# A change to a kernel

A Trainium2 kernel in Tile. Each change is traced through the code before it is run; then its result is given, and at the end why.

## The inputs

From the reference program:

~~~python
D_MODEL = 1024
BATCH = 1
SEQ = 256
DEPTH = 2
CHUNK = 64
Q_BLOCK = 128
D_RNN = 1024
N_RNN_BLOCKS = 8
RNN_BLOCK = D_RNN // N_RNN_BLOCKS
CONV_WIDTH = 4
LRU_C = 8.0
N_HEADS = 16
HEAD_DIM = 64
D_ATTN = N_HEADS * HEAD_DIM
D_FF = 2816
EPS = 1e-6
N_BRANCH = 2
OFF_LRU_X = 0
OFF_LRU_G = OFF_LRU_X + D_RNN
OFF_Q = OFF_LRU_G + D_RNN
OFF_K = OFF_Q + D_ATTN
OFF_V = OFF_K + D_ATTN
OFF_F = OFF_V + D_ATTN
OFF_GATE = OFF_F + N_HEADS
D_IN = OFF_GATE + N_BRANCH * D_MODEL
kernel_name = "hybrid_rglru_fox_macaron_encoder"
_drawn_inputs = setup_inputs
def setup_inputs(seed: int = 0) -> dict:
    key = jax.random.key(seed)
    ks = jax.random.split(key, 24)
    L, D, F = DEPTH, D_MODEL, D_FF
    nrm = lambda k, shape, fan_in: jax.random.normal(k, shape, jnp.float32) * (fan_in ** -0.5)
    gain = lambda k, shape: 1.0 + 0.02 * jax.random.normal(k, shape, jnp.float32)
    small = lambda k, shape: 0.01 * jax.random.normal(k, shape, jnp.float32)
    u = jax.random.uniform(ks[13], (L, D_RNN), jnp.float32, 0.9, 0.999)
    a0 = u ** (1.0 / LRU_C)
    lam = jnp.log(a0) - jnp.log1p(-a0)
    return {
        "x": jax.random.normal(ks[0], (BATCH, SEQ, D), jnp.float32),
        "g_ffn1": gain(ks[1], (L, D)),
        "w_up1": nrm(ks[2], (L, D, 2 * F), D),
        "w_down1": nrm(ks[3], (L, F, D), F),
        "g_mix": gain(ks[4], (L, D)),
        "w_in": nrm(ks[5], (L, D, D_IN), D),
        "b_gate": small(ks[6], (L, N_BRANCH * D)),
        "conv_w": nrm(ks[7], (L, CONV_WIDTH, D_RNN), CONV_WIDTH),
        "conv_b": small(ks[8], (L, D_RNN)),
        "w_a": nrm(ks[9], (L, N_RNN_BLOCKS, RNN_BLOCK, RNN_BLOCK), RNN_BLOCK),
        "b_a": small(ks[10], (L, D_RNN)),
        "w_x": nrm(ks[11], (L, N_RNN_BLOCKS, RNN_BLOCK, RNN_BLOCK), RNN_BLOCK),
        "b_x": small(ks[12], (L, D_RNN)),
        "lam": lam,
        "g_q": gain(ks[14], (L, HEAD_DIM)),
        "g_k": gain(ks[15], (L, HEAD_DIM)),
        "b_forget": jax.random.uniform(ks[16], (L, N_HEADS), jnp.float32, 1.0, 6.0),
        "w_lru_out": nrm(ks[17], (L, D_RNN, D), D_RNN),
        "w_attn_out": nrm(ks[18], (L, D_ATTN, D), D_ATTN),
        "w_o": nrm(ks[19], (L, D, D), D),
        "g_ffn2": gain(ks[20], (L, D)),
        "w_up2": nrm(ks[21], (L, D, 2 * F), D),
        "w_down2": nrm(ks[22], (L, F, D), F),
    }
def setup_inputs(seed=0):
    import zlib
    import numpy as np
    out = dict(_drawn_inputs(seed))
    spreads = {}
    factors = {'g_ffn1': 4.358,
     'g_mix': 5.119,
     'b_gate': 8.0,
     'conv_b': 2.969,
     'b_a': 8.0,
     'b_x': 8.0,
     'g_q': 8.0,
     'g_k': 8.0,
     'g_ffn2': 5.22}
    for name, (base, spread) in spreads.items():
        noise = np.random.default_rng([zlib.crc32(name.encode()), seed]).standard_normal(out[name].shape)
        drawn = base * np.exp(spread * noise) if base else spread * noise
        out[name] = __import__('jax').numpy.asarray(drawn.astype(out[name].dtype))
    for name, factor in factors.items():
        out[name] = (out[name] * factor).astype(out[name].dtype)
    return out
~~~

## The kernel

This version passes the check below. Parts that the changes do not touch are left out, as marked.

~~~python
from contextlib import ExitStack
import concourse.bass as bass
import concourse.tile as tile
from concourse import mybir
from concourse._compat import with_exitstack
from concourse.masks import make_identity
F32 = mybir.dt.float32
F32R = mybir.dt.float32r
U16 = mybir.dt.uint16
AF = mybir.ActivationFunctionType
ALU = mybir.AluOpType
AX = mybir.AxisListType
P = 128
D = 1024
KD = D // P
T = 256
NT = T // P
L = 2
FF = 2816
H = 16
DH = 64
EPS = 1e-6
OFF_LX, OFF_LG, OFF_Q, OFF_K, OFF_V, OFF_F = 0, 1024, 2048, 3072, 4096, 5120
OFF_GA = OFF_F + H
OFF_GB = OFF_GA + D
BIG = 1e30
FMAX = 3.0e38
RING = 6
RAW = 5
NSLOT = 12
NNAT = 4
NTMP = 3
NLIVE = 2
LEAD = 3
SLACK = 2.5
IDLE = 1.6
HSTEP = 3.0
LATE = 1.0
LAT = 0.3
LSIG = 2.6
POW = 2.3
SUMWAIT = 2.0
WARM0 = 10
WARM1 = 8
class Chain:
    def __init__(self, gen, ready, eng, bg, late):
        self.gen, self.ready, self.eng, self.bg, self.late = gen, ready, eng, bg, late
        self.over = False
        self.wait = None
class Rec:
    def __init__(self):
        self.user, self.free = None, False
class Sched:
    def __init__(self):
        self.t = {"p": 0.0, "a": 0.0, "d": 0.0, "g": 0.0}
        self.chains = []
        self.cur = None
        self.split = None
        self.table = "silu"
    @property
    def now(self):
        return self.t["p"]
    def use(self, eng, cost, dep=0.0):
        self.t[eng] = max(self.t[eng], dep, self.now) + cost
        return self.t[eng] + (LAT if eng != "p" else 0.0)
    def func(self, table):
        if table != self.table:
            self.table = table
            self.t["a"] = max(self.t["a"], self.now) + 1.3
    def busy(self, eng):
        return self.t[eng] - self.now
    def add(self, gen, ready=0.0, eng="p", bg=False, late=0.0):
        c = Chain(gen, ready, eng, bg, late)
        self.chains.append(c)
        return c
    def step(self, c, force=False):
        if force and c.wait is not None:
            self.need(c.wait)
        up, self.cur = self.cur, c
        c.wait = None
        try:
            r = next(c.gen)
            if isinstance(r, tuple):
                c.ready, c.eng = r
            else:
                c.wait = r
        except StopIteration:
            c.over = True
            self.chains.remove(c)
        self.cur = up
    def may(self, c):
        if c.wait is not None:
            if not c.wait.over:
                return False
            c.ready, c.wait = self.now - c.late, None
        if c.eng == "p":
            return c.ready + c.late <= self.now
        if c.bg and self.busy(c.eng) > SLACK:
            return False
        return c.ready <= max(self.now, self.t[c.eng]) + 0.05
    def hook(self):
        self.split(LEAD, None)
        for bg in (False, True):
            for c in list(self.chains):
                n = 0
                while c.bg == bg and not c.over and n < 6 and self.may(c):
                    self.step(c)
                    n += 1
        self.split(RING + 1, IDLE)
    def need(self, c):
        while not c.over:
            if c.wait is None:
                self.t["p"] = max(self.now, c.ready if c.eng == "p" else 0.0)
            self.step(c, True)
    def claim(self, ring, n):
        if len(ring) >= n:
            old = ring.pop(0)
            while not old.free:
                assert old.user is not None and old.user is not self.cur
                self.step(old.user, True)
        r = Rec()
        r.user = self.cur
        ring.append(r)
        return r
def act_c(n, ap=0):
    return 0.11 + 0.000833 * n + 0.093 * ap
def dve_c(n):
    return 0.09 + 0.00104 * n
# ... lines 129 to 135 left out
):
    nc = tc.nc
    S = Sched()
    const = ctx.enter_context(tc.tile_pool(name="const", bufs=1))
    raw_p = ctx.enter_context(tc.tile_pool(name="raw", bufs=RAW))
    whi_p = ctx.enter_context(tc.tile_pool(name="whi", bufs=RING))
    wlo_p = ctx.enter_context(tc.tile_pool(name="wlo", bufs=RING))
    slot_p = ctx.enter_context(tc.tile_pool(name="slot", bufs=1))
    nat_p = ctx.enter_context(tc.tile_pool(name="nat", bufs=NNAT))
    tmp_p = ctx.enter_context(tc.tile_pool(name="tmp", bufs=NTMP))
    att_p = ctx.enter_context(tc.tile_pool(name="att", bufs=NLIVE))
    sm_p = ctx.enter_context(tc.tile_pool(name="sm", bufs=2))
    dram = ctx.enter_context(tc.tile_pool(name="dram", bufs=1, space=bass.MemoryType.DRAM))
    ps_x = ctx.enter_context(tc.tile_pool(name="ps_x", bufs=2, space=bass.MemoryType.PSUM))
    ps_y = ctx.enter_context(tc.tile_pool(name="ps_y", bufs=2, space=bass.MemoryType.PSUM))
    ps_z = ctx.enter_context(tc.tile_pool(name="ps_z", bufs=4, space=bass.MemoryType.PSUM))
    cnt = [0]
    def nm(s):
        cnt[0] += 1
        return f"{s}_{cnt[0]}"
    def new(pool, shape, tag, dt=F32):
        return pool.tile(shape, dt, tag=tag, name=nm(tag))
    nat_ring, z_ring, y_ring, x_ring, tmp_ring = [], [], [], [], []
    held = [None]
    def new_nat(n=512):
        r = S.claim(nat_ring, NNAT)
        return new(nat_p, [P, n], "nat"), r
    def new_tmp(shape=None):
        r = S.claim(tmp_ring, NTMP)
        return new(tmp_p, shape or [P, 512], "tmp"), r
    def bank(pool, tag):
        return pool.tile([P, 512], F32, tag=tag, name=nm(tag))
    def ybank():
        r = S.claim(y_ring, 2)
        return bank(ps_y, "y"), r
    def zbank():
        r = S.claim(z_ring, 4)
        return bank(ps_z, "z"), r
    free_slots = list(range(NSLOT))
    def slot(shape, dt=F32):
        i = free_slots.pop(0)
        t = slot_p.tile(shape, dt, tag=f"s{i}", name=nm(f"s{i}"))
        return [t, i]
    def free(s):
        free_slots.append(s[1])
        s[0] = None
    def f32(ap):
        return ap.bitcast(F32)
    def bc(ap, n):
        return ap.unsqueeze(2).to_broadcast([ap.shape[0], ap.shape[1], n])
    hcs = []
    def plan(w, r0, c0, nk, ncol):
        hcs.append((w[r0:r0 + nk * P, c0:c0 + ncol].rearrange("(k p) n -> p k n", p=P), nk, ncol))
    def plan_block(w, c0, ncol=512):
        nk = 1024 // ncol
        for i in range(KD // nk):
            plan(w, i * nk * P, c0, nk, ncol)
    def plan_group(w, c0):
        for hf in range(2):
            plan_block(w, c0 + 512 * hf)
    CH = [(c * 512, min(512, FF - c * 512)) for c in range(6)]
    def plan_down(w, c):
        r0, n = CH[c]
        for hf in range(2):
            for i in range(n // 256):
                plan(w, r0 + 256 * i, hf * 512, 2, 512)
    def plan_ffn(wu, wd):
        for c, (f0, n) in enumerate(CH):
            plan_block(wu, f0, n)
            plan_block(wu, FF + f0, n)
            if c == 5:
                for hf in range(2):
                    for i in range(2):
                        plan(wd, CH[4][0] + 256 * i, hf * 512, 2, 512)
                    plan(wd, CH[5][0], hf * 512, 2, 512)
            elif c:
                plan_down(wd, c - 1)
# ... lines 213 to 229 left out
    NHC = len(hcs)
    raws = {}
    his = {}
    ready = {}
    used = [0] * NHC
    nxt = {"dma": 0, "hi": 0, "lo": 0, "pos": 0}
    def emit_dma(cuts=1):
        i = nxt["dma"]
        if i >= NHC:
            return
        nxt["dma"] += 1
        src, nk, ncol = hcs[i]
        t = new(raw_p, [P, nk, ncol], "raw")
        for c in range(cuts):
            ks = slice(c * nk // cuts, (c + 1) * nk // cuts)
            nc.sync.dma_start(out=t[:, ks], in_=src[:, ks])
        raws[i] = t
    def copy_any(out_, in_, n, dep, fast=False):
        a = max(S.t["a"], dep, S.now) + act_c(n)
        d = max(S.t["d"], dep, S.now) + dve_c(n if not fast else n // 2)
        if d < a:
            nc.vector.tensor_copy(out_, in_)
            S.t["d"] = d
        else:
            nc.scalar.copy(out_, in_)
            S.t["a"] = a
        return min(a, d) + LAT
    def can_hi():
        i = nxt["hi"]
        return i < NHC and i in raws and (i < RING or used[i - RING] == NT)
    def emit_hi():
        i = nxt["hi"]
        nxt["hi"] += 1
        _, nk, ncol = hcs[i]
        hi = new(whi_p, [P, nk, ncol], "whi", F32R)
        nc.scalar.copy(hi, raws[i])
        his[i] = hi, S.use("a", act_c(1024))
    def emit_lo():
        i = nxt["lo"]
        nxt["lo"] += 1
        _, nk, ncol = hcs[i]
        hi, end = his.pop(i)
        lo = new(wlo_p, [P, nk, ncol], "wlo", F32R)
        nc.vector.tensor_tensor(out=lo, in0=raws.pop(i), in1=f32(hi), op=ALU.subtract)
        S.use("d", dve_c(1024), end)
        ready[i] = (hi, lo)
        emit_dma()
    def split(lead, idle):
        if nxt["pos"] < 3:
            lead = 1
        if can_hi() and nxt["hi"] - nxt["pos"] <= lead and (idle is None or S.busy("a") < idle):
            emit_hi()
        i = nxt["lo"]
        if i in his and nxt["lo"] - nxt["pos"] <= lead and his[i][1] <= max(S.now, S.t["d"]) + 0.05 and (
                idle is None or S.busy("d") < idle):
            emit_lo()
    S.split = split
    def first_split(xT, gcol):
        _, nk, ncol = hcs[0]
        raw = raws.pop(0)
        hi, lo = new(whi_p, [P, nk, ncol], "whi", F32R), new(wlo_p, [P, nk, ncol], "wlo", F32R)
        ps, rz = zbank()
        quad(xn[:, 0, :512], ps)
        t, rt = new_tmp([P, 4, P])
        for c in range(2):
# ... lines 295 to 303 left out
        rz.free = rt.free = True
        ready[0] = (hi, lo)
        nxt["hi"] = nxt["lo"] = 1
        emit_dma()
    def get_hc(i):
        while nxt["lo"] <= i:
            if nxt["hi"] == nxt["lo"]:
                assert can_hi()
                emit_hi()
            emit_lo()
        nxt["pos"] = max(nxt["pos"], i)
        return ready[i]
    def visit(i, acc, lhs, k0, tok, first, last, fin=None):
        hi, lo = get_hc(i)
        _, nk, ncol = hcs[i]
        ts = slice(tok * P, tok * P + P)
        for kk in range(nk):
            st, sp = first and kk == 0, last and kk == nk - 1
            nc.tensor.matmul(acc, lhsT=lhs(0, k0 + kk)[:, ts], rhs=hi[:, kk, :], start=st, stop=False)
            nc.tensor.matmul(acc, lhsT=lhs(0, k0 + kk)[:, ts], rhs=lo[:, kk, :], start=False, stop=False)
            nc.tensor.matmul(acc, lhsT=lhs(1, k0 + kk)[:, ts], rhs=hi[:, kk, :], start=False, stop=sp)
            S.use("p", 3 * (ncol / 2400.0 + 0.0027))
            if kk == nk - 1:
                used[i] += 1
                if used[i] == NT:
                    ready.pop(i)
                if fin is not None:
                    fin()
            if kk * ncol % 512 == 0:
                S.hook()
    hpos = [0]
    def take(n):
        i = hpos[0]
        hpos[0] += n
        return i
    def block(lhs, evac, pool, ncol=512, norm=None, mixed=False):
# ... lines 340 to 346 left out
        for tok, i in order:
# ... lines 348 to 351 left out
            def fin():
                held[0] = r
                r.free = evac(tok, acc) is None
            if norm is not None:
                norm.before(tok, i * nk)
            visit(i0 + i, acc, lhs, i * nk, tok, i == 0, i == n - 1, fin if i == n - 1 else None)
    ident = const.tile([P, P], F32, name="ident")
    upper = const.tile([P, P], F32, name="upper")
    ones = const.tile([P, P], F32, name="ones")
    posm = const.tile([P, 2 * P], F32, name="posm")
    sgn = const.tile([P, 1], F32, name="sgn")
    twin = const.tile([2 * H, H], F32, name="twin")
    mhalf = const.tile([P, 8], F32, name="mhalf")
    lft = const.tile([P, NT, P], F32, name="lft")
    NROW = 90
    rows_s = slot([NROW, L, P])
    rows = rows_s[0]
    cols = const.tile([P, L, NROW], F32, name="cols")
    gqm = const.tile([P, L], F32, name="gqm")
    g1row = const.tile([KD, P], F32, name="g1row")
    g1col = const.tile([P, KD], F32, name="g1col")
    bfb = const.tile([P, L, H], F32, name="bfb")
    xn = const.tile([P, NT, D], F32, name="xn")
    ssq = const.tile([P, NT, 2], F32, name="ssq")
    msum = const.tile([P, NT], F32, name="msum")
    rstd = const.tile([P, NT], F32, name="rstd")
    R_G1, R_GM, R_G2, R_CW, R_CB, R_BA, R_BX, R_LAM, R_GQ, R_GK = 0, 8, 16, 24, 56, 64, 72, 80, 88, 89
    def load_rows(l):
        for r0, src in ((R_G1, g_ffn1), (R_GM, g_mix), (R_G2, g_ffn2), (R_CB, conv_b),
                        (R_BA, b_a), (R_BX, b_x), (R_LAM, lam)):
            nc.gpsimd.dma_start(out=rows[r0:r0 + KD, l, :], in_=src[l].rearrange("(k p) -> k p", p=P))
        nc.gpsimd.dma_start(out=rows[R_CW:R_CW + 32, l, :], in_=conv_w[l].rearrange("w (k p) -> (w k) p", p=P))
        for r0, src in ((R_GQ, g_q), (R_GK, g_k)):
            for e in range(2):
                nc.gpsimd.dma_start(out=rows[r0:r0 + 1, l, e * DH:(e + 1) * DH], in_=src[l:l + 1, :])
        nc.gpsimd.dma_start(out=bfb[:, l, :], in_=b_forget[l].partition_broadcast(P))
    def load_x(tok, hf):
        nc.sync.dma_start(out=xn[:, tok, hf * 512:(hf + 1) * 512],
                          in_=x_in[0, tok * P:(tok + 1) * P, hf * 512:(hf + 1) * 512])
    def quad(src, dst_ps, n=4):
        for j in range(n):
            nc.tensor.transpose(dst_ps[:, j * P:(j + 1) * P], src[:, j * P:(j + 1) * P], ident)
        S.use("p", 0.112 * n)
    def k4(ps, n=4):
        return ps.rearrange("p (k t) -> p k t", k=4)[:, :n, :]
    def scale_any(out_, in_, scale, n, fast=False):
        a = max(S.t["a"], S.now) + act_c(n, 1)
        d = max(S.t["d"], S.now) + dve_c(n if not fast else n // 2)
        if d < a:
            nc.vector.tensor_scalar(out=out_, in0=in_, scalar1=scale, scalar2=None, op0=ALU.mult)
            S.t["d"] = d
        else:
            nc.scalar.activation(out_, in_, AF.Copy, scale=scale)
            S.t["a"] = a
        return min(a, d) + LAT
    def split_seg(t, hi, lo, n=512):
        yield S.now, "a"
        nc.scalar.copy(hi, t)
        yield S.use("a", act_c(n)), "d"
        nc.vector.tensor_tensor(out=lo, in0=t, in1=f32(hi), op=ALU.subtract)
        S.use("d", dve_c(n))
    def turn(t, rt, tmp, dst, dep):
        m = tmp.shape[1]
        n = m * P
        yield dep, "a"
        flat = tmp.rearrange("p m t -> p (m t)")
        end = copy_any(flat.bitcast(U16).rearrange("p (e n) -> p e n", e=2),
                       t.bitcast(U16).rearrange("p (n e) -> p e n", e=2), 2 * n, dep)
        t16 = t.bitcast(U16).rearrange("p (m t) -> p m t", t=P)
        nc.sync.dma_start_transpose(out=t16, in_=flat.bitcast(U16))
        yield end + 6.0, "a"
        end = copy_any(dst.bitcast(U16).rearrange("p m (t e) -> p e m t", e=2), t16.rearrange("p (e m) t -> p e m t", e=2),
                       2 * n, S.now)
        rt.free = True
        yield end, "a"
    def xT_chain(tok, hf, gcol, xT, dep):
        xs = xn[:, tok, hf * 512:(hf + 1) * 512]
        yield dep, "p"
        ps, rz = zbank()
        quad(xs, ps)
        yield S.now, "d"
        t, rt = new_tmp([P, 4, P])
        nc.vector.tensor_tensor(out=t, in0=k4(ps), in1=bc(gcol[:, hf * 4:hf * 4 + 4], P), op=ALU.mult)
        rz.free = True
        ks, ts = slice(hf * 4, hf * 4 + 4), slice(tok * P, (tok + 1) * P)
        yield S.use("d", dve_c(512)), "a"
        yield from split_seg(t, xT[0][0][:, ks, ts], xT[1][0][:, ks, ts])
        rt.free = True
    def sum_chain(tok, hf, dep):
# ... lines 441 to 444 left out
        rj.free = True
# ... lines 446 to 453 left out
    def new_xT():
        return [slot([P, KD, T], F32R), slot([P, KD, T], F32R)]
    def pair(t):
        hi, lo = t[0][0], t[1][0]
        return lambda e, k: (lo if e else hi)[:, k, :]
    class Norm:
        def __init__(self, gcol):
            self.gcol, self.xT, self.done, self.sums = gcol, None, {}, {}
        def start(self, tok, hf, dep):
            if self.xT is None:
                self.xT = new_xT()
            self.done[tok, hf] = S.add(xT_chain(tok, hf, self.gcol, self.xT, dep), dep)
            self.sums[tok, hf] = S.add(sum_chain(tok, hf, dep + SUMWAIT), dep + SUMWAIT, "a")
        def lhs(self):
            return pair(self.xT)
        def before(self, tok, k):
            S.need(self.done[tok, k // 4])
        def scaled(self, tok):
            for hf in range(2):
                S.need(self.sums[tok, hf])
        def release(self):
            for s_ in self.xT:
                free(s_)
    def x_update(tok, hf, acc, alpha, nxn):
        xs = xn[:, tok, hf * 512:(hf + 1) * 512]
        nc.vector.scalar_tensor_tensor(out=xs, in0=acc, scalar=alpha, in1=xs, op0=ALU.mult, op1=ALU.add)
        dep = S.use("d", dve_c(512))
        if nxn is None:
            nc.sync.dma_start(out=out[0, tok * P:(tok + 1) * P, hf * 512:(hf + 1) * 512], in_=xs)
        else:
            nxn.start(tok, hf, dep)
    def rs(tok):
        return rstd[:, tok:tok + 1]
    def xbank():
        r = S.claim(x_ring, 2)
        return bank(ps_x, "x"), r
    def ffn(nrm, nxn, mixed=0):
# ... lines 491 to 494 left out
        def h_chain(c, tok, h, rh, dep):
            m = CH[c][1] // P
            hd, rd = new_tmp([P, m, P])
            yield from turn(h, rh, hd, hd, dep)
            ts = slice(tok * P, (tok + 1) * P)
            yield from split_seg(hd, hT[c][0][:, 0, :m, ts], hT[c][0][:, 1, :m, ts], m * P)
            rd.free = True
        def down(c, tok, hf, i0, last):
            m = CH[c][1] // 256
            if (tok, hf) not in dacc:
                dacc[tok, hf] = bank(ps_x, "x") if tok == 0 else bank(ps_y, "y")
            S.need(hch[c, tok])
            src = lambda e, k, h=hT[c][0]: h[:, e, k, :]
            for i in range(m):
                fin = None
                if last and i == m - 1:
                    fin = lambda: x_update(tok, hf, dacc[tok, hf], 0.5, nxn)
                visit(i0 + i, dacc[tok, hf], src, 2 * i, tok, c == 0 and i == 0, last and i == m - 1, fin)
        for c, (f0, n) in enumerate(CH):
            hT[c] = slot([P, 2, 4, T], F32R)
            s = {}
            def ev_g(tok, acc):
                nrm.scaled(tok)
                s[tok] = new_nat(n)
                S.func("silu")
                nc.scalar.activation(s[tok][0], acc, AF.Silu, scale=rs(tok))
                S.use("a", act_c(n, 1))
            def ev_u(tok, acc):
                h, rh = s[tok]
                nc.vector.scalar_tensor_tensor(out=h, in0=acc, scalar=rs(tok), in1=h, op0=ALU.mult, op1=ALU.mult)
                dep = S.use("d", dve_c(n), S.t["a"])
                hch[c, tok] = rh.user = S.add(h_chain(c, tok, h, rh, dep), dep)
            block(lhs, ev_g, xbank if c < mixed else zbank, n, nrm if c == 0 else None, c < mixed)
            block(lhs, ev_u, zbank, n)
            if 0 < c < 5:
                for hf in range(2):
# ... lines 531 to 541 left out
    ones_d = [dram.tile([P, 2, KD // 2, T], F32, name=f"ones_d{hf}") for hf in range(2)]
    def quarters(w):
        return [(e, slice(r, r + 32), slice(r ^ 32, (r ^ 32) + 32)) for e, r in ((0, 64 + 32 * w), (1, 32 * w))]
    def ones_chain():
        for hf in range(2):
            t = slot([P, 2, KD // 2, T])
            for w in range(2):
                for e, one, _ in quarters(w):
# ... lines 550 to 557 left out
    def load_fw(l):
        r, rr = new_tmp([P, KD, H])
        nc.sync.dma_start(out=r, in_=w_in[l, :, OFF_F:OFF_F + H].rearrange("(k p) n -> p k n", p=P))
        w = const.tile([P, KD, 2 * H], F32R, tag="fw", name=nm("fw"))
        fw[l] = w
        yield S.now + 8.0, "a"
        nc.scalar.copy(w[:, :, :H], r)
        yield S.use("a", 0.4), "d"
        nc.vector.tensor_tensor(out=w[:, :, H:], in0=r, in1=f32(w[:, :, :H]), op=ALU.subtract)
        S.use("d", 0.3)
        rr.free = True
    def logsig(dst, src, n):
        e = new(sm_p, [P, n], "ls_e")
        z = new(sm_p, [P, n], "ls_z")
        z2 = new(sm_p, [P, n], "ls_z2")
        p = new(sm_p, [P, n], "ls_p")
        v = nc.vector
        v.scalar_tensor_tensor(out=e, in0=src, scalar=-1.0, in1=src, op0=ALU.mult, op1=ALU.min)
# ... lines 576 to 590 left out
    def mix(l, nrm):
        lhs = nrm.lhs()
        col = lambda r, n=1: cols[:, l, r:r + n]
        done = lambda c: c.over
        wax = slot([P, 2, KD, P])
        nc.sync.dma_start(out=wax[0][:, 0], in_=w_a[l].rearrange("n c d -> c n d"))
        nc.sync.dma_start(out=wax[0][:, 1], in_=w_x[l].rearrange("n c d -> c n d"))
        xr = slot([P, KD, T])
        ri = [slot([P, KD, T]), slot([P, KD, T])]
        conv_c = []
        def lx_chain(hf, tok, nat, dep):
            tmp, rt = new_tmp([P, 4, P])
            yield from turn(nat[0], nat[1], tmp, ri[0][0][:, hf * 4:hf * 4 + 4, tok * P:(tok + 1) * P], dep)
            rt.free = True
        def conv_chain(hf, parts):
# ... lines 606 to 618 left out
        for hf in range(2):
            def ev_lx(tok, acc):
                nrm.scaled(tok)
                nat = new_nat()
                dep = scale_any(nat[0], acc, rs(tok), 512)
                nat[1].user = lxn[tok] = S.add(lx_chain(hf, tok, nat, dep), dep, "a")
                if tok == NT - 1:
                    conv_c.append(S.add(conv_chain(hf, (lxn[0], lxn[1])), dep, "a"))
            block(lhs, ev_lx, xbank, 512, nrm if hf == 0 else None)
        lf = new(sm_p, [P, NT, H], "lf")
        def f_chain():
            fps, rz = zbank()
            for k in range(KD):
                for e in range(2):
                    nc.tensor.matmul(fps[:2 * H, :T], lhsT=fw[l][:, k, :], rhs=lhs(e, k),
                                     start=(k == 0 and e == 0), stop=(k == KD - 1 and e == 1))
            yield S.use("p", 1.8), "d"
            fT, rf = new_tmp([2 * H, T])
            end = copy_any(fT, fps[:2 * H, :T], T, S.now)
            rz.free = True
            yield end, "p"
            fps, rz = zbank()
            for tok in range(NT):
                nc.tensor.matmul(fps[:, tok * H:(tok + 1) * H], lhsT=fT[:, tok * P:(tok + 1) * P], rhs=twin,
# ... lines 643 to 650 left out
        ghT = [None, None]
        gT = slot([P, KD, T])
        cl = new(sm_p, [P, KD], "cl")
        ncl = new(sm_p, [P, KD], "ncl")
        cum = att_p.tile([P, T], F32, tag="cum", name=nm("cum"), bufs=1)
        todo = []
        late = [None]
        def cum_chain(lfs):
            for g in range(4):
                nc.vector.tensor_copy(lft[:, :, g * 32:g * 32 + H], lfs.rearrange("p (t n) -> p t n", n=H))
            yield S.use("d", 0.4), "p"
            ps, rz = zbank()
            nc.tensor.matmul(ps[:, 0:P], lhsT=lft[:, 0, :], rhs=upper, start=True, stop=True)
            nc.tensor.matmul(ps[:, P:T], lhsT=lft[:, 0, :], rhs=ones, start=True, stop=False)
            nc.tensor.matmul(ps[:, P:T], lhsT=lft[:, 1, :], rhs=upper, start=False, stop=True)
            yield S.use("p", 0.75), "a"
            nc.scalar.activation(cum, ps[:, :T], AF.Copy, scale=sgn)
            S.use("a", act_c(T, 1))
            rz.free = True
        def lru_chain():
            for n in range(KD):
                if n % 4 == 0:
                    yield conv_c[n // 4]
                    yield S.t["d"], "p"
                ps, rz = zbank()
                ps = ps.rearrange("p (g t) -> p g t", g=2)
                for g in range(2):
# ... lines 678 to 685 left out
            free(wax)
            th = slot([P, KD, T])
            r, i_, t_ = ri[0][0], ri[1][0], th[0]
            yield S.now, "d"
            ll = new(sm_p, [P, KD], "ll")
            yield from logsig(ll, col(R_LAM, KD), KD)
            nc.vector.tensor_scalar(out=cl, in0=ll, scalar1=-8.0, scalar2=None, op0=ALU.mult)
            nc.vector.tensor_scalar(out=ncl, in0=ll, scalar1=8.0, scalar2=None, op0=ALU.mult)
            lfs = new(sm_p, [P, NT * H], "lfs")
            yield f_c
            yield from logsig(lfs, lf.rearrange("p t n -> p (t n)"), NT * H)
            late[0] = S.add(cum_chain(lfs), S.t["d"], "d")
            for n in range(KD):
# ... lines 699 to 713 left out
            yield S.t["d"], "a"
            for hf in range(2):
                ks = slice(hf * 4, hf * 4 + 4)
                S.func("sqrt")
                nc.scalar.activation(t_[:, ks], t_[:, ks], AF.Sqrt)
                S.use("a", act_c(1024))
            free(xr)
            s_end = S.t["a"]
            while len(todo) < 2 * NT:
                yield S.now + 0.5, "p"
            for c in todo:
                yield c
            for hf in range(2):
                yield S.now, "a"
                ks = slice(hf * 4, hf * 4 + 4)
                S.func("gelu")
                nc.scalar.activation(gT[0][:, ks], gT[0][:, ks], AF.Gelu_apprx_tanh)
                S.use("a", act_c(1024))
            tables[0] = True
            for hf in range(2):
                ks = slice(hf * 4, hf * 4 + 4)
                yield s_end, "d"
                nc.vector.tensor_tensor(out=i_[:, ks], in0=i_[:, ks], in1=t_[:, ks], op=ALU.mult)
                yield S.use("d", dve_c(1024)), "d"
                for n in range(hf * 4, hf * 4 + 4):
                    nc.vector.tensor_tensor_scan(t_[:, n, :], r[:, n, :], i_[:, n, :], 0.0, ALU.mult, ALU.add)
                    yield S.use("d", 0.34), "d"
                yield S.t["a"], "d"
                nc.vector.tensor_tensor(out=gT[0][:, ks], in0=gT[0][:, ks], in1=t_[:, ks], op=ALU.mult)
                S.use("d", dve_c(1024))
            free(ri[0])
            free(ri[1])
            free(th)
            ghT[0], ghT[1] = slot([P, KD, T], F32R), slot([P, KD, T], F32R)
            for hf in range(2):
                ks = slice(hf * 4, hf * 4 + 4)
                yield from split_seg(gT[0][:, ks], ghT[0][0][:, ks], ghT[1][0][:, ks], 1024)
            free(gT)
        tables = [False]
        f_c = S.add(f_chain(), S.now, "p")
        lru = S.add(lru_chain(), S.now, "p", True)
        def gT_chain(tok, hf, nat, dep):
            tmp, rt = new_tmp([P, 4, P])
            yield from turn(nat[0], nat[1], tmp, gT[0][:, hf * 4:hf * 4 + 4, tok * P:(tok + 1) * P], dep)
            rt.free = True
        for hf in range(2):
            def ev_lg(tok, acc):
                nat = new_nat()
                dep = scale_any(nat[0], acc, rs(tok), 512)
                nat[1].user = S.add(gT_chain(tok, hf, nat, dep), dep, "a")
                todo.append(nat[1].user)
            block(lhs, ev_lg, xbank)
        gates = []
        def gate_blocks(gi):
            g = slot([P, NT, D])
            gates.append(g)
            for hf in range(2):
                c0 = gi * D + hf * 512
                bg, rb = new_tmp()
                nc.sync.dma_start(out=bg, in_=b_gate[l, c0:c0 + 512].partition_broadcast(P))
                def ev_gate(tok, acc):
                    nc.vector.scalar_tensor_tensor(out=g[0][:, tok, hf * 512:(hf + 1) * 512], in0=acc, scalar=rs(tok),
                                                   in1=bg, op0=ALU.mult, op1=ALU.add)
                    S.use("d", dve_c(512))
                    rb.free = tok == NT - 1
                block(lhs, ev_gate, xbank)
        gate_blocks(0)
        V = slot([P, NT, D])
        for hf in range(2):
            def ev_v(tok, acc):
                scale_any(V[0][:, tok, hf * 512:(hf + 1) * 512], acc, rs(tok), 512)
            block(lhs, ev_v, xbank)
        qk = {}
        qk_c = {0: [], 1: []}
        def qk_chain(w, hf, tok, acc, r, sq, dep):
            yield dep, "d"
            rq = sm_p.tile([P, 8], F32, tag="rq", name=nm("rq"), bufs=4)
            nc.vector.tensor_reduce(out=rq, in_=sq[0].rearrange("p (h d) -> p h d", d=DH), axis=AX.X, op=ALU.add)
            sq[1].free = True
            nc.vector.tensor_scalar(out=rq, in0=rq, scalar1=1.0 / DH, scalar2=EPS, op0=ALU.mult, op1=ALU.add)
            d = S.use("d", dve_c(512) + 0.1)
            nc.gpsimd.tensor_tensor(out=rq, in0=rq, in1=mhalf, op=ALU.pow)
            yield d + POW, "d"
            nat = new_nat()
            h3 = lambda t: t.rearrange("p (h d) -> p h d", d=DH)
            nc.vector.scalar_tensor_tensor(out=h3(nat[0]), in0=h3(acc), scalar=rs(tok), in1=bc(rq, DH), op0=ALU.mult,
                                           op1=ALU.mult)
            r.free = True
            yield S.use("d", dve_c(512)), "p"
            ps, rz = zbank()
            quad(nat[0], ps)
            nat[1].free = True
            gcol = gqm[:, l:l + 1] if w == 0 else col(R_GK)
            for e in range(2):
                yield S.now, "d"
                b = slice(e * DH, e * DH + DH)
                scale_any(qk[w, hf][0][b, e, :, tok * P:(tok + 1) * P], k4(ps)[b], gcol[b], 512)
            rz.free = True
        def new_qk(w, hf):
            t = qk[w, hf] = slot([P, 2, KD // 2, T])
            for e, one, _ in quarters(w):
                nc.gpsimd.dma_start(out=t[0][one, e], in_=ones_d[hf][one, e])
        def bias_chain(hf):
            end = 0.0
            for w in range(2):
                for e, _, acc in quarters(w):
                    yield S.now, "d"
                    n = KD // 2
                    end = copy_any(qk[w, hf][0][acc, e], cum[acc].unsqueeze(1).to_broadcast([32, n, T]), n * T, S.now, True)
            yield end + LATE, "p"
        OT = {}
        obank = {}
        ot_c = []
        def ot_chain(q, ps, ry):
            if q % 2 == 0:
                OT[q // 2] = slot([P, 2, 4, T], F32R)
            o = OT[q // 2][0]
            ks = slice(q % 2 * 2, q % 2 * 2 + 2)
            yield from split_seg(ps.rearrange("p (j t) -> p j t", j=2), o[:, 0, ks], o[:, 1, ks])
            ry.free = True
        pv_c = {}
        def pair_chain(j):
            hf, jj = j // 4, j % 4
            yield S.now, "p"
            ps, rz = [], []
            for e in range(2):
                p_, r_ = zbank()
                ps.append(p_)
                rz.append(r_)
                for qb in range(2):
                    nk = (qb + 1) * P
                    nc.tensor.matmul(p_[:, qb * P:qb * P + nk], lhsT=qk[0, hf][0][:, e, jj, qb * P:(qb + 1) * P],
                                     rhs=qk[1, hf][0][:, e, jj, :nk], start=True, stop=True)
                S.use("p", 0.66)
            if jj == 3:
                for w in range(2):
                    free(qk[w, hf])
            pr = new(att_p, [P, 2, 3 * P], "pr")
            mn = new(sm_p, [P, 4], "mn")
            sums = new(sm_p, [P, 4], "sums")
            part = lambda e, qb: (slice(qb * P, (2 * qb + 1) * P), slice(2 * e + qb, 2 * e + qb + 1))
            rdy = []
            for e in range(2):
                for qb in range(2):
                    yield S.now, "d"
                    nk = (qb + 1) * P
                    o, c = part(e, qb)
                    nc.vector.tensor_tensor_reduce(out=pr[:, e, o], in0=ps[e][:, o], in1=posm[:, 2 * P - nk:], scale=1.0,
                                                   scalar=FMAX, op0=ALU.add, op1=ALU.min, accum_out=mn[:, c])
                    rdy.append(S.use("d", dve_c(nk) + 0.1))
                rz[e].free = True
            for e in range(2):
                for qb in range(2):
                    yield rdy[2 * e + qb], "a"
                    o, c = part(e, qb)
                    S.func("exp")
                    nc.scalar.activation(pr[:, e, o], pr[:, e, o], AF.Exp, bias=mn[:, c], scale=-1.0,
                                         accum_out=sums[:, c])
                    S.use("a", act_c((qb + 1) * P, 2))
            yield S.t["a"] + LAT, "d"
            rd = new(sm_p, [P, 4], "rd")
            nc.vector.reciprocal(rd, sums)
            S.use("d", 0.1)
            end = 0.0
            for e in range(2):
                for qb in range(2):
                    o, c = part(e, qb)
                    end = max(end, scale_any(pr[:, e, o], pr[:, e, o], rd[:, c], (qb + 1) * P, True))
            yield end, "p"
            pz = []
            for e in range(2):
                pz.append(zbank())
                quad(pr[:, e], pz[e][0], 3)
            if j >= 2:
                yield pv_c[j - 2]
            pt = new(att_p, [P, 2, 3 * P], "pt")
            end = 0.0
            for e in range(2):
                yield S.now, "a"
                end = max(end, copy_any(pt[:, e], pz[e][0][:, :3 * P], 3 * P, S.now))
                pz[e][1].free = True
            pv_c[j] = S.add(pv_chain(j, pt), end, "p", True, LATE)
        def pv_chain(j, pt):
            if j:
                yield pv_c[j - 1]
            q = j // 2
            if q not in obank:
                obank[q] = ybank()
            o = obank[q][0].rearrange("p (j t) -> p j t", j=2)[:, j % 2, :]
            for kb in range(2):
                for e in range(2):
                    vh = slice((2 * j + e) * DH, (2 * j + e + 1) * DH)
                    nc.tensor.matmul(o[e * DH:(e + 1) * DH, kb * P:], lhsT=V[0][:, kb, vh], rhs=pt[:, e, 2 * kb * P:(2 + kb) * P],
                                     start=kb == 0, stop=kb == 1)
            S.use("p", 1.0)
            if j % 2 == 1:
                c = S.add(ot_chain(q, *obank[q]), S.now, "a")
                obank[q][1].user = c
                ot_c.append(c)
        def att_chain():
            while not tables[0]:
                if lru.over:
                    break
                yield S.now + 0.5, "p"
            yield late[0]
            live = []
            for j in range(H // 2):
                for c in qk_c[j // 4]:
                    yield c
                if j % 4 == 0:
                    yield S.add(bias_chain(j // 4), S.now, "d")
                if len(live) >= NLIVE:
                    yield live.pop(0)
                live.append(S.add(pair_chain(j), S.now, "p", True, LATE))
                yield S.now + HSTEP, "p"
            for c in live:
                yield c
            yield pv_c[H // 2 - 1]
        att = None
        for hf in range(2):
            for w in range(2):
                new_qk(w, hf)
                def ev_qk(tok, acc):
                    r = held[0]
                    sq = new_tmp()
                    nc.scalar.activation(sq[0], acc, AF.Square, scale=rs(tok))
                    dep = S.use("a", act_c(512, 1))
                    c = S.add(qk_chain(w, hf, tok, acc, r, sq, dep), dep, "d", False, LATE)
                    r.user = sq[1].user = c
                    S.step(c)
                    qk_c[hf].append(c)
                    return c
                block(lhs, ev_qk, ybank if w > hf else xbank)
            if hf == 0:
                att = S.add(att_chain(), S.now, "p", True)
        gate_blocks(1)
        nrm.release()
        def open_gates(gi):
            for tok in range(NT):
                S.func("sigmoid")
                nc.scalar.activation(gates[gi][0][:, tok, :], gates[gi][0][:, tok, :], AF.Sigmoid)
                S.use("a", act_c(1024))
        open_gates(0)
        gA, gB = gates[0][0], gates[1][0]
        S.need(lru)
        for hf in range(2):
            def ev_lo(tok, acc):
                sl = gA[:, tok, hf * 512:(hf + 1) * 512]
                nc.vector.tensor_tensor(out=sl, in0=acc, in1=sl, op=ALU.mult)
                S.use("d", dve_c(512))
            block(pair(ghT), ev_lo, xbank)
        free(ghT[0])
        free(ghT[1])
        S.need(att)
        for c in ot_c:
            S.need(c)
        free(V)
        open_gates(1)
        mT = [slot([P, KD, T], F32R), slot([P, KD, T], F32R)]
        m_c = {0: [], 1: []}
        def m_chain(tok, hf, m, dep):
            yield dep, "p"
            ps, rz = zbank()
            quad(m, ps)
            ks, ts = slice(hf * 4, hf * 4 + 4), slice(tok * P, (tok + 1) * P)
            yield from split_seg(k4(ps), mT[0][0][:, ks, ts], mT[1][0][:, ks, ts])
            rz.free = True
        for hf in range(2):
            def ev_ao(tok, acc):
                sl = slice(hf * 512, (hf + 1) * 512)
                m = gB[:, tok, sl]
                nc.vector.tensor_tensor(out=m, in0=acc, in1=m, op=ALU.mult)
                S.use("d", dve_c(512))
                nc.vector.tensor_tensor(out=m, in0=m, in1=gA[:, tok, sl], op=ALU.add)
                dep = S.use("d", dve_c(512))
                m_c[tok].append(S.add(m_chain(tok, hf, m, dep), dep))
            block(lambda e, k: OT[k // 4][0][:, e, k % 4, :], ev_ao, xbank)
        free(OT[0])
        free(OT[1])
        return mT, gates, m_c
    def mix_out(mT, gates, m_c, nxn):
        lhs = pair(mT)
        for hf in range(2):
            i0 = take(4)
            for tok in range(NT):
                acc = bank(ps_x, "x")
                for i in range(4):
                    if hf == 0 and i % 2 == 0:
                        S.need(m_c[tok][i // 2])
                    visit(i0 + i, acc, lhs, 2 * i, tok, i == 0, i == 3,
                          (lambda: x_update(tok, hf, acc, 1.0, nxn)) if i == 3 else None)
        for s_ in mT + gates:
            free(s_)
    def consts():
        nc.vector.memset(mhalf, -0.5)
        nc.gpsimd.memset(ones, 1.0)
        nc.gpsimd.affine_select(out=upper, in_=ones, pattern=[[1, P]], compare_op=ALU.is_ge, fill=0.0,
                                base=0, channel_multiplier=-1)
        nc.gpsimd.memset(posm, 0.0)
        nc.gpsimd.affine_select(out=posm[:, P:], in_=posm[:, P:], pattern=[[-1, P]], compare_op=ALU.is_ge, fill=BIG,
                                base=0, channel_multiplier=1)
        nc.gpsimd.memset(lft, 0.0)
        for q in range(4):
            nc.gpsimd.memset(sgn[32 * q:32 * q + 32], -1.0 if q % 2 else 1.0)
        nc.vector.tensor_tensor(out=twin, in0=ident[:2 * H, 0:H], in1=ident[:2 * H, H:2 * H], op=ALU.add)
    def rows_chain():
        yield 20.0, "p"
        for l in range(L):
            load_rows(l)
        yield S.now + 70.0, "p"
        for l in range(L):
            ps, rz = zbank()
            nc.tensor.transpose(ps[:, :NROW], rows[:, l, :], ident[:NROW, :NROW])
            yield S.use("p", 0.12), "d"
            nc.vector.tensor_copy(cols[:, l, :], ps[:, :NROW])
            nc.vector.tensor_scalar(out=gqm[:, l:l + 1], in0=cols[:, l, R_GQ:R_GQ + 1], scalar1=-(DH ** -0.5),
                                    scalar2=None, op0=ALU.mult)
            S.use("d", 0.3)
            rz.free = True
        free(rows_s)
        yield from ones_chain()
        yield from load_fw(0)
    def program():
        nc.scalar.dma_start(out=g1row, in_=g_ffn1[0].rearrange("(k p) -> k p", p=P))
        make_identity(nc, ident)
        load_x(0, 0)
        emit_dma(2)
        load_x(1, 0)
        emit_dma()
        load_x(0, 1)
        load_x(1, 1)
        for _ in range(RAW - 2):
            emit_dma()
        def warm(n):
            for _ in range(n):
                nc.tensor.transpose(wps[:, :P], ident, ident)
        wps = bank(ps_x, "x")
        warm(WARM0)
        ps, rz = zbank()
        nc.tensor.transpose(ps[:, :KD], g1row, ident[:KD, :KD])
        nc.vector.tensor_copy(g1col, ps[:, :KD])
        rz.free = True
# ... lines 1056 to 1070 left out
        for l in range(L):
            nx = Norm(cols[:, l, R_GM:R_GM + KD])
            if l:
                S.add(load_fw(l), S.now, "a")
            ffn(nrm, nx, 1 if l == 0 else 0)
            if l == 0:
                S.need(rows_c)
            nrm, nx = nx, Norm(cols[:, l, R_G2:R_G2 + KD])
            mix_out(*mix(l, nrm), nx)
            nrm = nx
            nx = Norm(cols[:, l + 1, R_G1:R_G1 + KD]) if l + 1 < L else None
            ffn(nrm, nx)
            nrm = nx
    with tc.manual_schedule():
        program()
_INS = ['x', 'g_ffn1', 'w_up1', 'w_down1', 'g_mix', 'w_in', 'b_gate', 'conv_w', 'conv_b', 'w_a', 'b_a', 'w_x',
        'b_x', 'lam', 'g_q', 'g_k', 'b_forget', 'w_lru_out', 'w_attn_out', 'w_o', 'g_ffn2', 'w_up2', 'w_down2']
_OUTS = [((1, 256, 1024), 'float32')]
def kernel(**inputs):
    import numpy as _np
    import concourse.bacc as _bacc
    import concourse.tile as _tile
    from concourse import mybir as _mybir
    from concourse.bass_utils import run_bass_kernel_spmd as _run
    nc = _bacc.Bacc("TRN2", target_bir_lowering=False, num_devices=1)
    arrays, args = {}, []
    for name in _INS:
        a = _np.ascontiguousarray(inputs[name])
        arrays[f"in_{name}_dram"] = a
        args.append(nc.dram_tensor(f"in_{name}_dram", a.shape, _mybir.dt.from_np(a.dtype), kind="ExternalInput").ap())
    for i, (shape, dtype) in enumerate(_OUTS):
        dt = _mybir.dt.from_np(_np.dtype(dtype))
        args.append(nc.dram_tensor(f"out_{i}_dram", shape, dt, kind="ExternalOutput").ap())
# ... lines 1104 to 1108 left out
~~~

## The check

Each version is built for the chip and then run in the instruction-level simulator with its race detector on. The run must end, and the outputs must be finite and agree with the reference within bounds. A version can fail by a data race, a semaphore race, a deadlock, NaN or inf, wrong values, a read of memory that it has not written, or a refusal by the build. The simulator fills memory that was never written with NaN and refuses most reads of bytes that still belong to an earlier tile. Tile gives a tile its slot at its first write; tiles of one tag take their slots in the order in which the code first writes them, while other ready work may be reordered; a deadlock over slots is found when the kernel is built.

## Change 1, to the kernel above

~~~diff
--- before.py
+++ after.py
@@ -831,9 +831,11 @@
             ks = slice(q % 2 * 2, q % 2 * 2 + 2)
             yield from split_seg(ps.rearrange("p (j t) -> p j t", j=2), o[:, 0, ks], o[:, 1, ks])
             ry.free = True
-        pv_c = {}
+        pv_c, pairs = {}, []
         def pair_chain(j):
             hf, jj = j // 4, j % 4
+            if j in (4, 6):
+                yield pairs[j // 2]
             yield S.now, "p"
             ps, rz = [], []
             for e in range(2):
@@ -848,7 +850,12 @@
             if jj == 3:
                 for w in range(2):
                     free(qk[w, hf])
-            pr = new(att_p, [P, 2, 3 * P], "pr")
+            home = None
+            if j > 3 and j % 2:
+                home = slot([P, 2, 2, 3 * P])
+                pr, pt = home[0][:, 0], home[0][:, 1]
+            else:
+                pr, pt = new(att_p, [P, 2, 3 * P], "pr"), None
             mn = new(sm_p, [P, 4], "mn")
             sums = new(sm_p, [P, 4], "sums")
             part = lambda e, qb: (slice(qb * P, (2 * qb + 1) * P), slice(2 * e + qb, 2 * e + qb + 1))
@@ -879,22 +886,18 @@
                 for qb in range(2):
                     o, c = part(e, qb)
                     end = max(end, scale_any(pr[:, e, o], pr[:, e, o], rd[:, c], (qb + 1) * P, True))
-            yield end, "p"
-            pz = []
-            for e in range(2):
-                pz.append(zbank())
-                quad(pr[:, e], pz[e][0], 3)
-            if j >= 2:
-                yield pv_c[j - 2]
-            pt = new(att_p, [P, 2, 3 * P], "pt")
-            end = 0.0
-            for e in range(2):
-                yield S.now, "a"
-                end = max(end, copy_any(pt[:, e], pz[e][0][:, :3 * P], 3 * P, S.now))
-                pz[e][1].free = True
-            pv_c[j] = S.add(pv_chain(j, pt), end, "p", True, LATE)
-        def pv_chain(j, pt):
+            if pt is None:
+                if j >= 2:
+                    yield pv_c[3 if j == 6 else j - 2]
+                pt = new(att_p, [P, 2, 3 * P], "pt")
+            rp = Rec()
+            b6 = lambda t: t.rearrange("p e (m t) -> p (e m) t", t=P)
+            yield from turn(pr.rearrange("p e n -> p (e n)"), rp, b6(pt), b6(pt), end)
+            end = S.cur.ready
+            pv_c[j] = S.add(pv_chain(j, pt, home), end, "p", True, LATE)
+        def pv_chain(j, pt, home):
             if j:
+                yield pairs[j - 1]
                 yield pv_c[j - 1]
             q = j // 2
             if q not in obank:
@@ -906,6 +909,8 @@
                     nc.tensor.matmul(o[e * DH:(e + 1) * DH, kb * P:], lhsT=V[0][:, kb, vh], rhs=pt[:, e, 2 * kb * P:(2 + kb) * P],
                                      start=kb == 0, stop=kb == 1)
             S.use("p", 1.0)
+            if home is not None:
+                free(home)
             if j % 2 == 1:
                 c = S.add(ot_chain(q, *obank[q]), S.now, "a")
                 obank[q][1].user = c
@@ -922,9 +927,10 @@
                     yield c
                 if j % 4 == 0:
                     yield S.add(bias_chain(j // 4), S.now, "d")
-                if len(live) >= NLIVE:
+                while len(live) >= (NLIVE if j < 4 else 2 * NLIVE):
                     yield live.pop(0)
-                live.append(S.add(pair_chain(j), S.now, "p", True, LATE))
+                pairs.append(S.add(pair_chain(j), S.now, "p", True, LATE))
+                live.append(pairs[j])
                 yield S.now + HSTEP, "p"
             for c in live:
                 yield c
~~~

### Trace

1. The diff, hunk by hunk.
 - `pairs = []` beside `pv_c`, and `if j in (4, 6): yield pairs[j // 2]` at the head of `pair_chain`.
 - For j = 5 and 7, `pr` and `pt` are the two halves of `home = slot([P, 2, 2, 3 * P])` instead of att_p tiles of tags `pr` and `pt`.
 - The PE transposes of `pr` into two z banks and their copies are replaced by `turn(...)` (u16 copy, DMA transpose on sync, u16 copy). The `pt` guard becomes `pv_c[3 if j == 6 else j - 2]`.
 - `pv_chain` takes `home`, first yields `pairs[j - 1]`, and frees `home` after its matmuls.
 - `att_chain` admits up to 4 live pairs from j = 4, and records each in `pairs`.

2. Values through `turn`. The source is `pr` as [P, 768]; `tmp` and `dst` are `b6(pt)`, [P, 6, 128], so m = 6 and n = 768. The first copy writes `flat` as u16 [P, 2, 768], low halves then high halves. `dma_start_transpose` writes `t16` [P, 12, 128] over the bytes of `pr` from [P, 1536] u16. The second copy takes "p (e m) t" and puts each half back as "p m (t e)". Block (e, m) of `pt` is thus the transpose of the 128 columns at m*128 of `pr[:, e]`, as `quad(pr[:, e], ..., 3)` gave. 16-bit integers pass through fp32 exactly. The Trainium skill's DMA page asks for 2-byte elements, an SBUF destination, an HWDGE queue and partitions in multiples of 16: all hold.

3. Does `tmp` equal to `dst` overwrite bytes that the DMA still reads? The second copy also reads `t16`, which the DMA writes, and Tile tracks both the read-after-write on `pr` and the write-after-read on `pt`. `h_chain` uses the same form, `turn(h, rh, hd, hd, dep)`. Two transposing streams would corrupt each other, but every printed one is issued from sync.

4. Shapes with `home`. `home[0][:, 0]` is [P, 2, 384], contiguous over 768 elements, so "p e n -> p (e n)" and the u16 bitcast are legal. It takes 6144 bytes per partition; slot tags already hold [P, 8, 256] fp32 at 8192. `pr` is fully written: qb = 0 covers 0:128 and qb = 1 covers 128:384. `pt` is written in full by the first copy before anything reads it.

5. PV operands: `pt[:, e, 2*kb*P:(2+kb)*P]` is 0:256 and 256:384, on an fp32 view as before. PSUM use falls, since the two z banks per pair are gone; `rz[e].free` for the score banks is still set after the min. `rp = Rec()` sits in no ring, so setting its `free` affects nothing.

6. The `pr` tag, two buffers, first writes for j = 0, 1, 2, 3, 4, 6. For j = 2 and 3 the live limit of 2 forces pairs 0 and 1 over. Pair 4 yields `pairs[2]`, leaving only 3 outstanding. Pair 6 yields `pairs[3]`, leaving only 4. The last reader of `pr` is `turn`'s second copy, inside the pair chain, so "over" covers it.

7. The `pt` tag, same j. Pair 2 waits for `pv_c[0]`, 3 for `pv_c[1]`, 4 for `pv_c[2]`, and 6 for `pv_c[3]`. Does each key exist? Pair 4 has `pairs[2]` over and pair 6 has `pairs[3]` over; pairs 2 and 3 follow the popped pairs 0 and 1. `pv_c[j]` is assigned as the last statement, so an over pair has its key. `pv_c[3]` over implies 2, 1 and 0 over, so two buffers suffice even if pairs 3 and 4 write in swapped order.

8. Do the waits form a cycle? `pv_chain` j needs `pairs[j - 1]` and `pv_c[j - 1]`. Pair j needs at most `pv_c[j - 2]`, hence `pairs[j - 3]`, and `pairs[2]` or `pairs[3]`. All indices fall, so forced stepping through `need` ends, and no generator re-enters itself. `yield pairs[j - 1]` is what makes `pv_c[j - 1]` present when pairs finish out of order.

9. Slot count, NSLOT = 12. When pair 5 asks, with lru over: xT 2, ghT 2, gates 2, V 1, qk of hf 1 2, OT[0] 1, making 10, so `home` is the 11th. Pair 7 asks after its own `free(qk[w, hf])`: 10 - 2 + 2 = 10. OT[1] is popped only in `ot_chain` q = 2, after pv 5 freed its home. Could lru still hold ri, th and gT? Before pair 5, `att_chain` waits for `qk_c[1]`, two blocks of about 10 us each after att is added, and lru stands earlier in the chain list. The unchanged program already needs 12 slots with lru over (xT 2, ghT 2, gates 2, V, qk 4, OT[0]). The new request is below that.

10. `free(home)` comes after the eight matmuls are emitted, and every access to `pr` was emitted in the pair. The next holder of that tag therefore waits only on earlier instructions.

11. The tags `mn`, `sums` and `rd` stay in `sm_p` with two buffers while up to four pairs may live. Can a third `mn` be first written while two older ones still await their Exp? That could be a slot cycle at build. `mn` lives from a pair's first min to its fourth Exp: about 1.5 us of DVE and 1.8 us of ACT. The long part of a pair is now `turn`, whose 6 us come after all three tiles are dead. Pairs 4 and 5 are added `HSTEP` = 3 us apart; the copies of `bias_chain(1)` precede pair 4, so pair 3's Exps are normally out before pair 5. Pair 6 waits for `pairs[3]`, and pair 7 comes 3 us after 6. `hook` steps chains in list order, up to six steps each, so older pairs emit their Exps first unless ACT stays above `SLACK` for long. No line forbids the bad order, however.

12. In the forced path of `S.need(att)`, `att_chain` needs pairs 2 and 3 at the pops, then 4, 5, 6 and 7 one after another. `mn` lifetimes do not overlap there. Home 5 and home 7 may both live, which step 9 allows.

13. Lines left out: parts of `block`, `lru_chain` and `ones_chain`, among others; the verdict does not rest on them.

14. Weighing. Values are exact, the `pr` and `pt` buffers are guarded by `yield pairs[j // 2]` and `pv_c[...]`, and slots stay below the old peak. The riskiest new access is the first write of `mn` by pairs 5 to 7 over two buffers. It has no guard of its own and is held off by `HSTEP`, list order, the live limit and the waits of pairs 4 and 6 on `pairs[2]` and `pairs[3]`; if it goes wrong, the build can find a deadlock. The spacing outlasts the short lifetimes, so the forecast is a pass.

Verdict before the run: it passes the check (chance of passing: 68 in 100).

### Result

The version passed the check.

## Why change 1 passed

A near version deadlocked:

~~~text
DeadlockException: Deadlock detected!
Tile pr_637_3344 (needed by I-3347, InstCustomDveAnt from kernel.py::866) is waiting for a slot of tag 'pr' of pool 'att' (bufs=2); all of that tag's slots are held by pr_610_3200, pr_618_3245.
If the tiles on a line above must be live at the same time, raise bufs= for their tag or give some of them another tag.
  line 1106, in kernel: with _tile.TileContext(nc) as tc:
~~~

From that version to this one:

~~~diff
--- before.py
+++ after.py
@@ -832,7 +832,9 @@
             yield from split_seg(ps.rearrange("p (j t) -> p j t", j=2), o[:, 0, ks], o[:, 1, ks])
             ry.free = True
-        pv_c = {}
+        pv_c, pairs = {}, []
         def pair_chain(j):
             hf, jj = j // 4, j % 4
+            if j in (4, 6):
+                yield pairs[j // 2]
             yield S.now, "p"
             ps, rz = [], []
@@ -887,5 +889,5 @@
             if pt is None:
                 if j >= 2:
-                    yield pv_c[j - 2]
+                    yield pv_c[3 if j == 6 else j - 2]
                 pt = new(att_p, [P, 2, 3 * P], "pt")
             rp = Rec()
@@ -896,4 +898,5 @@
         def pv_chain(j, pt, home):
             if j:
+                yield pairs[j - 1]
                 yield pv_c[j - 1]
             q = j // 2
@@ -927,5 +930,6 @@
                 while len(live) >= (NLIVE if j < 4 else 2 * NLIVE):
                     yield live.pop(0)
-                live.append(S.add(pair_chain(j), S.now, "p", True, LATE))
+                pairs.append(S.add(pair_chain(j), S.now, "p", True, LATE))
+                live.append(pairs[j])
                 yield S.now + HSTEP, "p"
             for c in live:
~~~

The easiest place to break is the `pr` tag of `att_p`, which has `bufs=NLIVE`, two slots. Before the change, `if len(live) >= NLIVE` kept at most two pairs alive, so the live limit itself guarded the tag.

The change admits `2 * NLIVE` pairs from j = 4. Odd pairs above 3 use `slot`, but pairs 4 and 6 still take `pr`. At j = 4 `live` holds pairs 2 and 3 and nothing is popped; at j = 6 only pair 2 is popped, so pairs 3 and 4 may remain. `yield pairs[j // 2]` makes pair 4 wait for pair 2 and pair 6 for pair 3. The last reader of `pr`, the second copy in `turn`, is emitted inside the pair chain, so a finished pair has issued all its reads.

The near version lacks that yield and the `pairs` list. Its message shows a third `pr` tile wanted by I-3347 while pr_610_3200 and pr_618_3245 hold both slots. It does not name the pairs; likely pair 4 against 2 and 3. The deciding rule, from the message, is that a first write needs a free slot of its tag; from the code, the older tiles' last reads had likely not yet been emitted, and under `tc.manual_schedule()` each engine issues in the order written, so with those reads, or work they need, behind the waiting write, neither slot could come free.

On a chip. No chip run of this version is shown, and a pass in the simulator leaves that open.

The trace in hindsight. Step 10 miscounts: `pv_chain` emits four matmuls, two values of `kb` times two of `e`, not eight; its conclusion does not depend on the count. Step 6 decided it: it listed the first writes of `pr` as j = 0, 1, 2, 3, 4, 6 and closed pairs 4 and 6 with `pairs[2]` and `pairs[3]`, which is exactly what the near version lacked.

Step 14 ranked `mn` as the riskiest access, while the near run broke on `pr`. The passing version still has that unguarded `mn` spacing; its build settles that this order makes no slot cycle, nothing more.

Step 9's closing against an unfinished lru, and step 11's, rested on estimated timing. Step 13 rightly set the left-out parts of `lru_chain` and `ones_chain` aside.

To carry over. When a change raises the number of chains alive beyond a tag's `bufs`, list which chains still first-write that tag and find, for each, what lets one of the older tiles that hold its slots finish its last access without work placed behind that first write (here, for `pr`, the waits on `pairs[2]` and `pairs[3]`).
